# A change to a kernel

A Trainium2 kernel in Tile. Each change is traced through the code before it is run; then its result is given, and at the end why.

## The inputs

From the reference program:

~~~python
D_MODEL = 1024
BATCH = 1
SEQ = 2048
DEPTH = 1
CHUNK = 64
RWKV_HEADS = 16
RWKV_HEAD_DIM = 64
RWKV_WIDTH = RWKV_HEADS * RWKV_HEAD_DIM
DECAY_LORA = 64
ICLR_LORA = 64
S5_GROUPS = 32
S5_GROUP_DIM = 16
S5_WIDTH = S5_GROUPS * S5_GROUP_DIM
S5_STATE = 64
SHIFT_WIDTH = 3 * RWKV_WIDTH + DECAY_LORA + ICLR_LORA
IN_WIDTH = SHIFT_WIDTH + RWKV_WIDTH + 2 * S5_WIDTH + 2 * D_MODEL
SPLIT_POINTS = (SHIFT_WIDTH,
                SHIFT_WIDTH + RWKV_WIDTH,
                SHIFT_WIDTH + RWKV_WIDTH + S5_WIDTH,
                SHIFT_WIDTH + RWKV_WIDTH + 2 * S5_WIDTH,
                SHIFT_WIDTH + RWKV_WIDTH + 2 * S5_WIDTH + D_MODEL)
RWKV_SPLITS = (RWKV_WIDTH, 2 * RWKV_WIDTH, 3 * RWKV_WIDTH, 3 * RWKV_WIDTH + DECAY_LORA)
RMS_EPS = 1e-6
LNX_EPS = 64e-5
DT_MIN = 1e-3
DT_MAX = 1e-1
kernel_name = 'rwkv7_s5_gated_hybrid_block'
_first_inputs = setup_inputs
_narrow_inputs = setup_inputs
~~~

The reference program's inputs, by name, type and shape:

~~~text
x: float32 [1, 2048, 1024]
norm_g: float32 [1, 1024]
w_in: float32 [1, 1024, 7296]
mu_shift: float32 [1, 3200]
w0: float32 [1, 1024]
w_up: float32 [1, 64, 1024]
a0: float32 [1, 1024]
a_up: float32 [1, 64, 1024]
k_k: float32 [1, 1024]
k_a: float32 [1, 1024]
r_k: float32 [1, 16, 64]
lnx_g: float32 [1, 1024]
lnx_b: float32 [1, 1024]
lam_re: float32 [1, 32, 64]
lam_im: float32 [1, 32, 64]
log_dt: float32 [1, 32]
b_re: float32 [1, 32, 64, 16]
b_im: float32 [1, 32, 64, 16]
c_re: float32 [1, 32, 16, 64]
c_im: float32 [1, 32, 16, 64]
d_skip: float32 [1, 32, 16]
w_glu: float32 [1, 512, 1024]
b_glu: float32 [1, 1024]
p_a: float32 [1, 1024, 1024]
p_b: float32 [1, 512, 1024]
w_out: float32 [1, 1024, 1024]
final_g: float32 [1024]
~~~

## The kernel

This version passes the check below. Parts that the changes do not touch are left out, as marked.

~~~python
import math
from itertools import chain
from contextlib import ExitStack
import concourse.bass as bass
import concourse.tile as tile
from concourse import mybir
from concourse._compat import with_exitstack
from concourse.masks import make_identity
F32 = mybir.dt.float32
F32R = mybir.dt.float32r
AF = mybir.ActivationFunctionType
ALU = mybir.AluOpType
PSUM = bass.MemoryType.PSUM
DRAM = bass.MemoryType.DRAM
P = 128
T = 2048
D = 1024
NP = 8
TB = 512
NTB = T // TB
C = 64
NC = TB // C
G = 32
GB = 4
SC = 8
NCH = T // SC
EH = math.exp(-0.5)
MAGIC = 12582912.0
RATE = 7.0
SKIP = ()
SOLVE = 6
GAP = 4
LAG = 4
KEEP = 1
ALT = 2
LAG2 = 5
YJ = 28
P1 = 13
P2 = 21
TAIL = 1.3
# ... lines 41 to 43 left out
class Woven:
    def __init__(self, eng):
        self.eng, self.chain, self.due = eng, iter(()), 0
    def step(self):
        if self.due and next(self.chain, 0) == 0:
            self.due = 0
        self.due = max(self.due - 1, 0)
    def catch_up(self, left=0):
        while self.due > left:
            self.step()
    def __getattr__(self, name):
        f = getattr(self.eng, name)
        def call(*a, **kw):
            r = f(*a, **kw)
            self.step()
            return r
        return call
# ... lines 61 to 92 left out
):
# ... lines 94 to 100 left out
    const = ctx.enter_context(tc.tile_pool(name="const", bufs=1))
    wp = ctx.enter_context(tc.tile_pool(name="wp", bufs=2))
    psg = ctx.enter_context(tc.tile_pool(name="psg", bufs=2, space=PSUM))
    psm = ctx.enter_context(tc.tile_pool(name="psm", bufs=3, space=PSUM))
    dram = ctx.enter_context(tc.tile_pool(name="dram", bufs=1, space=DRAM))
    def dtile(name, shape):
        return dram.tile(shape, F32, tag=name, name=name)
# ... lines 108 to 115 left out
    def ctile(name, shape, dt=F32):
        return const.tile(shape, dt, tag=name, name=name)
# ... lines 118 to 120 left out
    ones = wp.tile([P, 4, P], F32, tag="raw", name="ones")[:, 0, :]
# ... lines 122 to 144 left out
    def params():
        prows = wp.tile([P, 4, P], F32, tag="raw", name="prows")[0:101, 0, :]
        o = 0
        for src, n in ((mu_shift, 25), (w0, 8), (a0, 8), (k_k, 8), (k_a, 8), (r_k, 8), (lnx_g, 8), (lnx_b, 8), (d_skip, 4), (b_glu, 8), (norm_g, 8)):
# ... lines 149 to 154 left out
        pps = psm.tile([P, 512], F32, tag="m", name="pps")
# ... lines 156 to 165 left out
    def mu(i):
        return prm[:, i:i + 1]
    def omm(i):
        return pd[:, i:i + 1]
    def col(base, i, tl=None):
        tl = prm if tl is None else tl
        return tl[:, base + i:base + i + 1]
    def dma_w(src, nk, name, alt=False):
        raws = []
        for a in range(0, nk, 4):
            if a and alt:
                raw = hp.tile([P, 4, P], F32, tag="xa", name=f"raw_{name}_{a}")
            else:
                raw = wp.tile([P, 4, P], F32, tag="raw", name=f"raw_{name}_{a}")
            pool.dma_start(out=raw, in_=src[a * P:(a + 4) * P, :].rearrange("(k p) c -> p k c", p=P))
            raws.append(raw)
        return raws
    rest_ = []
    def split_later(hi, lo, src):
        act.copy(hi, src)
        rest_.append(lambda: dve.tensor_tensor(out=lo, in0=src, in1=hi.bitcast(F32), op=ALU.subtract))
    def split_w(raw, name, later=False):
        hi = wp.tile([P, 4, P], F32R, tag="whi", bufs=3, name=f"whi_{name}")
        lo = wp.tile([P, 4, P], F32R, tag="wlo", bufs=3, name=f"wlo_{name}")
        (split_later if later else split)(hi, lo, raw)
        return hi, lo
    def load_w(src, nk, name):
        return [split_w(raw, f"{name}_{i}") for i, raw in enumerate(dma_w(src, nk, name))]
    def gemm_g(ps, w, xs, nk, n=2):
        xhi, xlo = xs
        for k in range(nk):
            hi, lo = w[k // 4]
            pe.matmul(ps, hi[:, k % 4, :], xhi[:, k, :], start=(k == 0), stop=False)
            pe.matmul(ps, hi[:, k % 4, :], xlo[:, k, :], start=False, stop=False)
            pe.matmul(ps, lo[:, k % 4, :], xhi[:, k, :], start=False, stop=(k == nk - 1))
            if k % n == n - 1:
                yield 3 * n
    def gemm(ps, w, xs, nk):
        for _ in gemm_g(ps, w, xs, nk):
            pass
    def split(hi, lo, src, scale=None):
        if scale is None:
            act.copy(hi, src)
            dve.tensor_tensor(out=lo, in0=src, in1=hi.bitcast(F32), op=ALU.subtract)
        else:
            act.activation(out=hi, in_=src, func=AF.Copy, scale=scale)
            dve.scalar_tensor_tensor(out=lo, in0=src, scalar=scale, in1=hi.bitcast(F32), op0=ALU.mult, op1=ALU.subtract)
    phr = ctx.enter_context(ExitStack())
    hp = phr.enter_context(tc.tile_pool(name="hp", bufs=2, side="right"))
    phz = ctx.enter_context(ExitStack())
    zp = phz.enter_context(tc.tile_pool(name="zp", bufs=3, side="right"))
    gp = phz.enter_context(tc.tile_pool(name="gp", bufs=2, side="right"))
    ph1 = ExitStack()
    if True:
        one = ph1.enter_context(tc.tile_pool(name="one", bufs=1))
        phu = ExitStack()
        u1 = phu.enter_context(tc.tile_pool(name="u1", bufs=1, side="right"))
        sm = ph1.enter_context(tc.tile_pool(name="sm", bufs=3))
        pst = phu.enter_context(tc.tile_pool(name="pst", bufs=2, space=PSUM))
        pso = phu.enter_context(tc.tile_pool(name="pso", bufs=1, space=PSUM))
        drx = ph1.enter_context(tc.tile_pool(name="drx", bufs=2, space=DRAM))
        carry = one.tile([P, 25], F32, tag="carry", name="carry")
        pool.memset(carry, 0.0)
        phup = ExitStack()
        up = phup.enter_context(tc.tile_pool(name="up", bufs=2))
        ust = up.tile([P, NP, C], F32, tag="ust", bufs=1, name="ust")
        pool.memset(ust, 0.0)
        HS = (slice(0, 64), slice(64, 128))
        def drain(g):
            for _ in g:
                pass
        selr = one.tile([P, 32], F32, tag="selr", name="selr")
# ... lines 238 to 240 left out
        onec = one.tile([P, 2], F32, tag="onec", name="onec")
# ... lines 242 to 244 left out
        def c3(t):
            return t.rearrange("p (c t) -> p c t", t=C)
        H, XW, XA, Z, GT, U = {}, {}, {}, {}, {}, {}
        def scaled(ss, xs):
            for xq in xs:
                dve.tensor_scalar(out=xq, in0=xq, scalar1=ss[:, 0:1], scalar2=None, op0=ALU.mult)
        def rstd(ss):
            dve.tensor_tensor(out=ss[:, 0:1], in0=ss[:, 0:1], in1=ss[:, 1:2], op=ALU.add)
            dve.tensor_scalar(out=ss[:, 0:1], in0=ss[:, 0:1], scalar1=1.0 / D, scalar2=1e-6, op0=ALU.mult, op1=ALU.add)
            pool.tensor_tensor(out=ss[:, 0:1], in0=ss[:, 0:1], in1=mhalf, op=ALU.pow)
        def turn(tb, j, q, xq):
            hhi, hlo = H[tb]
            ps = psm.tile([P, 4, P], F32, tag="m", name=f"tps_{tb}_{j}_{q}")
            for i in range(4):
                pe.transpose(ps[:, i, :], xq[:, i * P:(i + 1) * P], ident)
            for i in range(4):
                k = 4 * q + i
                hi, lo = hhi[:, k, j * P:(j + 1) * P], hlo[:, k, j * P:(j + 1) * P]
                act.activation(out=hi, in_=ps[:, i, :], func=AF.Copy, scale=col(93, k))
                rest_.append(lambda hi=hi, lo=lo, src=ps[:, i, :], k=k: dve.scalar_tensor_tensor(out=lo, in0=src, scalar=col(93, k), in1=hi.bitcast(F32), op0=ALU.mult, op1=ALU.subtract))
        def new_h(tb):
            H[tb] = tuple(hp.tile([P, 8, TB], F32R, tag=t_, name=f"{t_}{tb}") for t_ in ("hhi", "hlo"))
        def phase_a_early(tb):
            new_h(tb)
            xs, sss = {}, {}
            def load(j):
                for q in range(2):
                    xs[j, q] = zp.tile([P, TB], F32, tag="rk"[q], name=f"x_{tb}_{j}_{q}")
                    sp.dma_start(out=xs[j, q], in_=x[tb * TB + j * P:tb * TB + (j + 1) * P, 512 * q:512 * q + 512])
            def front(j):
                ss = sss[j] = sm.tile([P, 2], F32, tag="ss", name=f"ss_{tb}_{j}")
                for q in range(2):
                    junk = zp.tile([P, TB], F32, tag="v", bufs=4, name=f"junk_{tb}_{j}_{q}")
                    act.activation(out=junk, in_=xs[j, q], func=AF.Square, accum_out=ss[:, q:q + 1])
                rstd(ss)
            NJ = TB // P
            load(0)
            load(1)
            par = params()
            next(par)
            load(2)
            front(0)
            front(1)
            scaled(sss[0], (xs[0, 0], xs[0, 1]))
            drain(par)
            for j in range(NJ):
                if j + 1 < NJ:
                    scaled(sss[j + 1], (xs[j + 1, 0], xs[j + 1, 1]))
                if j + 2 < NJ:
                    front(j + 2)
                for q in range(2):
                    turn(tb, j, q, xs[j, q])
                    settle()
                if j + 3 < NJ:
                    load(j + 3)
                for q in range(2):
                    load_x(1, j, q)
        XL = {}
        def load_x(tb, j, q):
            if tb < NTB and j < TB // P:
                t0 = tb * TB + j * P
                if tb == 1 and j < 3:
                    pl, tag = u1, ("tha", "G", "kh", "eG", "y", "ysq")[2 * j + q]
                else:
                    pl, tag = gp, "xh"
                XL[tb, j, q] = pl.tile([P, TB], F32, tag=tag, name=f"x_{tb}_{j}_{q}")
                (sp if tb == 1 else pool).dma_start(out=XL[tb, j, q], in_=x[t0:t0 + P, 512 * q:512 * q + 512])
        SS = {}
        def square(tb, j, q):
            if tb == NTB:
                return None
            if q == 0:
                SS[tb, j] = sm.tile([P, 2], F32, tag="ss", name=f"ss_{tb}_{j}")
            ss = SS[tb, j]
            junk = psm.tile([P, 512], F32, tag="m", name=f"junk_{tb}_{j}_{q}")
            act.activation(out=junk, in_=XL[tb, j, q], func=AF.Square, accum_out=ss[:, q:q + 1])
            return ss
        def phase_a_second(tb):
            new_h(tb)
            def front(j):
                if j < TB // P:
                    for q in range(2):
                        ss = square(tb, j, q)
                    rstd(ss)
                    return ss
            ss = front(0)
            yield
            for j in range(TB // P):
                scaled(ss, (XL[tb, j, 0], XL[tb, j, 1]))
                yield
                yield
                turn(tb, j, 0, XL.pop((tb, j, 0)))
                yield
                turn(tb, j, 1, XL.pop((tb, j, 1)))
                ss = front(j + 1)
                yield
        def phase_a_late(tb):
            new_h(tb)
            if (tb, 0, 0) not in XL:
                for q in range(2):
                    load_x(tb, 0, q)
                yield
                yield
            if (tb, 0) not in SS:
                square(tb, 0, 0)
            for j in range(TB // P):
                nxt = (tb, j + 1) if j + 1 < TB // P else (tb + 1 if tb > 1 else NTB, 0)
                ss = square(tb, j, 1)
                rstd(ss)
                yield
                scaled(ss, (XL[tb, j, 0], XL[tb, j, 1]))
                yield
                for q in range(2):
                    turn(tb, j, q, XL.pop((tb, j, q)))
                    load_x(*nxt, q)
                    yield
                square(*nxt, 0)
                yield
        def shift(ps, dst, ci):
            act.activation(out=dst, in_=ps, func=AF.Copy, scale=omm(ci))
            def rest():
                dve.scalar_tensor_tensor(out=dst[:, 1:TB], in0=ps[:, 0:TB - 1], scalar=mu(ci), in1=dst[:, 1:TB], op0=ALU.mult, op1=ALU.add)
                dve.scalar_tensor_tensor(out=dst[:, 0:1], in0=carry[:, ci:ci + 1], scalar=mu(ci), in1=dst[:, 0:1], op0=ALU.mult, op1=ALU.add)
                act.copy(carry[:, ci:ci + 1], ps[:, TB - 1:TB])
            rest_.append(rest)
        late = []
        YA, YL = set(), set()
        DONE = dict(r=0, v=0)
        units = [(p, tb) for half in range(2) for p in range(NP) for tb in (2 * half, 2 * half + 1)]
        NU = len(units)
        def flush():
            for _ in range(len(late)):
                late.pop(0)()
        def settle():
            for _ in range(len(rest_)):
                rest_.pop(0)()
        class Job:
            def __init__(self, src, tbs, name, fin):
                self.src, self.tbs, self.name, self.fin = src, tbs, name, fin
                self.raws, self.w, self.bg, self.end, self.pre, self.need = None, [], None, None, None, None
                self.alt = False
            def dma(self):
                if self.raws is None:
                    self.raws = dma_w(self.src, 8, self.name, self.alt)
            def split(self, i):
                self.dma()
                while len(self.w) <= i:
                    self.w.append(split_w(self.raws[len(self.w)], f"{self.name}_{len(self.w)}", True))
            def run(self):
                pss = [psg.tile([P, TB], F32, tag="g", name=f"p{self.name}_{tb}") for tb in self.tbs]
                if self.pre:
                    self.pre()
                for a in range(2):
                    self.split(a)
                    hi, lo = self.w[a]
                    for i, tb in enumerate(self.tbs):
                        xhi, xlo = H[tb]
                        ps = pss[i]
                        for k in range(4):
                            kk_ = 4 * a + k
                            pe.matmul(ps, hi[:, k, :], xhi[:, kk_, :], start=(kk_ == 0), stop=False)
                            pe.matmul(ps, hi[:, k, :], xlo[:, kk_, :], start=False, stop=False)
                            pe.matmul(ps, lo[:, k, :], xhi[:, kk_, :], start=False, stop=(kk_ == 7))
                            if k == 1:
                                if self.bg:
                                    next(self.bg, None)
                                yield
                        if a == 1:
                            late.append(lambda tb=tb, ps=ps: self.fin(tb, ps))
                        if self.bg:
                            next(self.bg, None)
                        if self.end and a == 1 and tb == self.tbs[-1]:
                            for _ in self.end:
                                settle()
                        yield
        LEFT = [0]
        def stream(js):
            js = list(js)
            LEFT[0] = sum(4 * len(j.tbs) for j in js)
            js[0].split(1)
            settle()
            js[1].dma()
            lastbg = None
            for i, j in enumerate(js):
                nxt = js[i + 1] if i + 1 < len(js) else None
                nx2 = js[i + 2] if i + 2 < len(js) else None
                while j.need and not j.need():
                    flush()
                    settle()
                    if lastbg:
                        next(lastbg, None)
                    yield 1
                lastbg = j.bg
                ny = 4 * len(j.tbs)
                for y, _ in enumerate(j.run()):
                    if y == 0 and nx2 and nx2.alt and nxt.alt:
                        nx2.dma()
                    if y == ny // 4 and nxt:
                        nxt.split(0)
                    if y == ny - 2:
# ... lines 445 to 450 left out
                    yield
                    settle()
            flush()
            settle()
            flush()
            settle()
        def with_bg(js, g, gap, end=True):
            def spaced():
                for _ in g:
                    for _ in range(gap):
                        yield
            b = spaced()
            for j in js:
                j.bg = b
            if end:
                js[-1].end = b
            return js
        def lora(tbs):
            def fin(tb, ps):
                zl = gp.tile([P, TB], F32, tag="sq", name=f"zl{tb}")
                shift(ps, zl, 24)
                XW[tb] = hp.tile([P, TB], F32R, tag="xw", name=f"xw{tb}")
                XA[tb] = hp.tile([P, TB], F32R, tag="xa", name=f"xa{tb}")
                def more():
                    act.activation(out=zl[0:64], in_=zl[0:64], func=AF.Tanh)
                    act.copy(XA[tb][64:128], zl[64:128])
                    act.copy(XW[tb][0:64], zl[0:64])
                    def last():
                        dve.tensor_tensor(out=XA[tb][0:64], in0=zl[64:128], in1=XA[tb][64:128].bitcast(F32), op=ALU.subtract)
                        dve.tensor_tensor(out=XW[tb][64:128], in0=zl[0:64], in1=XW[tb][0:64].bitcast(F32), op=ALU.subtract)
                    rest_.append(last)
                late.append(more)
            j = Job(w_in[:, 3072:3200], tbs, f"lora{tbs[0]}", fin)
            j.need = lambda: tbs[0] < 2 or DONE["r"] > 12 + tbs[0]
            return [j]
        def rkv(p, tbs):
            jobs = []
            for i, key in enumerate(("r", "k", "v")):
                def fin(tb, ps, i=i, key=key):
                    dst = zp.tile([P, TB], F32, tag=key, bufs=4 if key == "v" else 3, name=f"z{key}{tb}_{p}")
                    shift(ps, dst, i * 8 + p)
                    rest_.append(lambda: Z.__setitem__((p, tb, key), dst))
                j = Job(w_in[:, i * D + p * P:i * D + (p + 1) * P], tbs, f"{key}{p}{tbs[0]}", fin)
                last = units.index((p, tbs[-1]))
                j.need = lambda key=key, last=last: last - (4 if key == "v" else 3) < DONE["v" if key == "v" else "r"]
                jobs.append(j)
            return jobs
        base = {"u": 4224, "ga": 3200, "gb": 4736, "ma": 5248, "mb": 6272}
        def extra(kind, i, tbs):
            c0 = base[kind] + i * P
            def fin(tb, ps):
                nm = f"{kind}{i}_{tb}"
                t = gp.tile([P, TB], F32, tag="sq", name="ex" + nm)
                if kind == "gb" or kind == "ga":
                    act.activation(out=t, in_=ps, func=AF.Tanh, scale=0.5)
                    def rest():
                        GA.add((kind, i, tb))
                        dve.scalar_tensor_tensor(out=t, in0=t, scalar=1.0, in1=ps, op0=ALU.add, op1=ALU.mult)
                        pool.dma_start(out=(gb_d if kind == "gb" else ga_d)[tb][i * P:(i + 1) * P, :], in_=t)
                    rest_.append(rest)
                elif kind == "u":
                    tv, pv_ = t.rearrange("p (s c) -> p s c", s=SC), ps.rearrange("p (c s) -> p s c", s=SC)
                    for s in range(SC):
                        act.copy(tv[:, SC - 1 - s, :], pv_[:, s, :])
                    pool.dma_start(out=us_d[i][:, :, tb * 64:(tb + 1) * 64], in_=t.rearrange("p (s c) -> p s c", s=SC))
                else:
                    act.activation(out=t, in_=ps, func=AF.Tanh, scale=0.5)
                    dst = sa_d if kind == "ma" else sb_d
                    pool.dma_start(out=dst[tb][i * P:(i + 1) * P, :], in_=t)
            return Job(w_in[:, c0:c0 + P], tbs, f"{kind}{i}{tbs[0]}", fin)
        def load_ya(tb):
            hhi = hp.tile([P, 8, TB], F32R, tag="hhi", name=f"yhi{tb}")
            hlo = hp.tile([P, 8, TB], F32R, tag="hlo", name=f"ylo{tb}")
            H[NTB + tb] = (hhi, hlo)
            raws = []
            for k in range(9):
                while k < 8 and (k, tb) not in YA:
                    yield
                if k < 8:
                    raws.append(gp.tile([P, TB], F32, tag="xh", name=f"yraw{tb}_{k}"))
# ... lines 531 to 540 left out
        def stage_a(m, tbs):
            sgs = {}
            def pre():
                for tb in tbs:
                    sgs[tb] = gp.tile([P, TB], F32, tag="sq", name=f"sg{m}_{tb}")
                    sp.dma_start(out=sgs[tb], in_=sa_d[tb][m * P:(m + 1) * P, :])
            def fin(key, ps):
                tb = key - NTB
                dve.scalar_tensor_tensor(out=sgs[tb], in0=sgs[tb], scalar=1.0, in1=ps, op0=ALU.add, op1=ALU.mult)
                sp.dma_start(out=pa_d[tb][m * P:(m + 1) * P, :], in_=sgs[tb])
            j = Job(p_a[:, m * P:(m + 1) * P], tuple(NTB + tb for tb in tbs), f"pa{m}_{tbs[0]}", fin)
            j.pre, j.alt = pre, 8 * tbs[0] + m >= ALT
            j.need = lambda: DONE["r"] == NU and all(tb in YL for tb in tbs)
            return j
        LW = {}
        GA = set()
        def lora_dma(p):
            lraw = wp.tile([P, 2, P], F32, tag="lraw", bufs=1, name=f"lraw_{p}_{len(LW)}")
            for i, src in enumerate((w_up, a_up)):
                for j in range(2):
                    sp.dma_start(out=lraw[64 * j:64 * j + 64, i, :], in_=src[0, :, p * P:(p + 1) * P])
            return lraw
        def lora_w(p, half, lraw):
            n = f"_{p}_{half}"
            lhi = wp.tile([P, 2, P], F32R, tag="lhi", bufs=1, name="lhi" + n)
            llo = wp.tile([P, P], F32R, tag="llo", bufs=1, name="llo" + n)
            act.copy(lhi, lraw)
            for j in range(2):
                dve.tensor_tensor(out=llo[HS[j]], in0=lraw[HS[j], j, :], in1=lhi[HS[j], j, :].bitcast(F32), op=ALU.subtract)
            LW[p, half] = (lhi, llo)
        def prep1(p, tb):
            n = f"_{p}_{tb}"
            r, k, v = Z[p, tb, "r"], Z[p, tb, "k"], Z.pop((p, tb, "v"))
            xw, xa = XW[tb], XA[tb]
            u = U[p, tb] = dict(v=v)
            lhi, llo = LW[p, tb // 2]
            psi = psm.tile([P, TB], F32, tag="m", name="psi" + n)
            pe.matmul(psi, lhi[:, 1, :], xa, start=True, stop=False)
            pe.matmul(psi, llo[64:128, :], xa[64:128, :], start=False, stop=True)
            th = u1.tile([P, TB], F32, tag="tha", name="tha" + n)
            act.activation(out=th, in_=psi, func=AF.Tanh, bias=col(33, p, pd), scale=0.5)
            psw = psm.tile([P, TB], F32, tag="m", name="psw" + n)
            pe.matmul(psw, lhi[:, 0, :], xw, start=True, stop=False)
            pe.matmul(psw, llo[0:64, :], xw[0:64, :], start=False, stop=True)
            g = u1.tile([P, TB], F32, tag="G", name="G" + n)
# ... lines 586 to 588 left out
            sq = gp.tile([P, TB], F32, tag="sq", name="sq" + n)
            kh = u1.tile([P, TB], F32, tag="kh", name="kh" + n)
# ... lines 591 to 596 left out
            eg = u1.tile([P, TB], F32, tag="eG", name="eG" + n)
# ... lines 598 to 601 left out
            pss = psm.tile([P, TB], F32, tag="m", name="pss" + n)
# ... lines 603 to 605 left out
            dd = sm.tile([P, NC], F32, tag="dd", name="dd" + n)
# ... lines 607 to 613 left out
            bk = u1.tile([P, NC, 3, C], F32, tag="BK", name="BK" + n)
# ... lines 615 to 620 left out
            dec = sm.tile([P, NC, 1], F32, tag="dec", name="dec" + n)
            dve.tensor_copy(dec, c3(eg)[:, :, C - 1:C])
            ar = up.tile([P, NC, 2 * C], F32, tag="AR", bufs=3, name="AR" + n)
# ... lines 624 to 630 left out
        def post1(p, tb):
            n = f"_{p}_{tb}"
            u = U[p, tb]
            po = u["po"]
            y = u1.tile([P, TB], F32, tag="y", name="y" + n)
            act.copy(y, po)
            u["y"] = y
        def post1b(p, tb):
            n = f"_{p}_{tb}"
            u = U[p, tb]
            sq = u1.tile([P, TB], F32, tag="ysq", name="ysq" + n)
            act.activation(out=sq, in_=u["y"], func=AF.Square)
            u["ysq"] = sq
            gt = GT[p, tb] = gp.tile([P, TB], F32, tag="gt", bufs=1, name="gt" + n)
            sp.dma_start(out=gt, in_=ga_d[tb][p * P:(p + 1) * P, :])
        def bcast2(dst, src):
            for h in range(2):
                sp.dma_start(out=dst[HS[h]], in_=src[h].partition_broadcast(64))
        def sums(a, b, i):
            ps = psm.tile([P, TB], F32, tag="m", name=f"sums{i}")
# ... lines 651 to 654 left out
            rows = u1.tile([P, TB], F32, tag="ysq", name=f"rows{i}")
            yield
            sd = drx.tile([4, TB], F32, tag="sd", name=f"sd{i}")
            sd2 = drx.tile([2, TB], F32, tag="sd2", name=f"sd2{i}")
# ... lines 659 to 664 left out
            if b:
                cmp_ = sm.tile([P, 8], F32, tag="cmp", name=f"cmp{i}")
                sp.dma_start(out=cmp_, in_=sd[0:2].rearrange("r (a b) -> (r a) b", b=8))
            if a:
                rkb = U[a]["rkb"] = u1.tile([P, TB], F32, tag="rkv", bufs=3, name=f"rkb{i}")
                bcast2(rkb, sd[2:4])
            yield
            if b:
# ... lines 673 to 675 left out
                rs = U[b]["rs"] = u1.tile([P, TB], F32, tag="ysq", name=f"rs{i}")
# ... lines 677 to 689 left out
            dve.scalar_tensor_tensor(out=y, in0=u["rkv"], scalar=col(73, p), in1=y, op0=ALU.add, op1=ALU.add)
# ... lines 691 to 697 left out
        def prep2(p, tb):
# ... lines 699 to 701 left out
            at = up.tile([P, NC, 2, 2 * C], F32, tag="AT", name="AT" + n)
            ld = drx.tile([2, 2, NC, 32, 32], F32, tag="ld", name="ld" + n)
            for c2 in range(NC // 4):
                pas = [psm.tile([P, 4, 2 * C], F32, tag="m", name=f"A{n}_{c2}_{h}") for h in range(2)]
# ... lines 706 to 723 left out
            ix = u1.tile([P, 32, 32], F32, tag="IX", name="IX" + n)
# ... lines 725 to 727 left out
            bt = up.tile([P, NC, 2, C], F32, tag="BT", name="BT" + n)
            for h in range(2):
                pb = psm.tile([P, NC, C], F32, tag="m", name=f"pb{n}_{h}")
# ... lines 731 to 734 left out
            su = up.tile([P, NC, P], F32, tag="SU", name="SU" + n)
            u.update(su=su, at=at, bt=bt)
            pv = psm.tile([P, NC, C], F32, tag="m", name="pv" + n)
# ... lines 738 to 745 left out
            rf = u1.tile([P, 8, 32], F32, tag="RF", name="RF" + n)
            tm = u1.tile([P, 8, 32], F32, tag="TM", name="TM" + n)
# ... lines 748 to 751 left out
            def solve():
                for s in range(31):
                    na, nt = s // 4 + 1, 31 - s
                    raw_dve.tensor_tensor(
                        out=tm[:, 0:na, 0:nt], in0=rf[:, 0:na, s:s + 1].to_broadcast([P, na, nt]),
                        in1=ix[:, s:s + 1, s + 1:32].to_broadcast([P, na, nt]), op=ALU.mult)
                    yield
                    raw_dve.tensor_tensor(out=rf[:, 0:na, s + 1:32], in0=rf[:, 0:na, s + 1:32], in1=tm[:, 0:na, 0:nt], op=ALU.add)
                    yield
# ... lines 761 to 767 left out
            rd = drx.tile([2, 2, NC, 8, 4, 32], F32, tag="rd", name="rd" + n)
# ... lines 769 to 771 left out
            r64 = up.tile([P, NC, C], F32, tag="R64", name="R64" + n)
# ... lines 773 to 780 left out
            t11 = u1.tile([P, NC, 32], F32, tag="TM", name="T11" + n)
            zt = u1.tile([P, NC, 32], F32, tag="RF", name="ZT" + n)
# ... lines 783 to 785 left out
            pz = psm.tile([P, TB], F32, tag="m", name="pz" + n)
# ... lines 787 to 796 left out
            pr = psm.tile([P, TB], F32, tag="m", name="pr" + n)
# ... lines 798 to 805 left out
        def scan(p, tb):
# ... lines 807 to 809 left out
            po = u["po"] = pso.tile([P, TB], F32, tag="o", name="po" + n)
            for c in range(NC):
                dec = decs[:, c, :]
                cur = su[:, c, :]
                px = pst.tile([P, 512], F32, tag="st", name=f"px{n}_{c}")
                for h in range(2):
                    pe.matmul(px[HS[h], 0:C], at[:, c, h, 0:C], cur[:, HS[h]], start=True, stop=True)
                rh = sm.tile([P, C], F32, tag="rh", name=f"rh{n}_{c}")
                dve.tensor_copy(rh, px[:, 0:C])
                us = sm.tile([P, C], F32, tag="us", name=f"us{n}_{c}")
# ... lines 820 to 825 left out
                pu = pst.tile([P, 512], F32, tag="st", name=f"pu{n}_{c}")
# ... lines 827 to 831 left out
                pn = pst.tile([P, 512], F32, tag="st", name=f"pn{n}_{c}")
# ... lines 833 to 845 left out
        MU, AD, SU = ALU.mult, ALU.add, ALU.subtract
        S5 = {}
        def tt(o_, a, b, op):
            dve.tensor_tensor(out=o_, in0=a, in1=b, op=op)
        def ts(o_, a, s1, op0, s2=None, op1=None):
            if op1 is None:
                dve.tensor_scalar(out=o_, in0=a, scalar1=s1, scalar2=None, op0=op0)
            else:
                dve.tensor_scalar(out=o_, in0=a, scalar1=s1, scalar2=s2, op0=op0, op1=op1)
        def s5_setup():
            pages = {}
            def st(name, shape=None, tag=None):
                shape = shape or [P, G]
                n = math.prod(shape[1:])
                key = tag or "r"
                pg = pages.get(key)
                if pg is None or pg[1] + n > TB:
                    pg = pages[key] = [zp.tile([P, TB], F32, tag=key, bufs=4 if key == "v" else 3, name="s5_" + name), 0]
                t_ = pg[0][:, pg[1]:pg[1] + n]
                pg[1] += n
                if len(shape) == 2:
                    return t_
                return t_.rearrange("p (a b) -> p a b", b=shape[2]) if len(shape) == 3 else t_.rearrange("p (a b c) -> p a b c", b=shape[2], c=shape[3])
            lam = u1.tile([G, 2, 2, C], F32, tag="kh", name="lamrows")
# ... lines 870 to 889 left out
            for i, t_ in enumerate((lr, li)):
                ps = psm.tile([P, 512], F32, tag="m", name=f"lamps{i}")
# ... lines 892 to 897 left out
            x1 = u1.tile([P, G, 16], F32, tag="tha", name="x1")
            x2 = u1.tile([P, G, 16], F32, tag="G", name="x2")
            tb3 = u1.tile([P, G, 16], F32, tag="eG", name="tb3")
# ... lines 901 to 944 left out
            def cmul(dr, di, ar_, ai_, br_, bi_, tmp):
                tt(dr, ar_, br_, MU)
                tt(tmp, ai_, bi_, MU)
                tt(di, ar_, bi_, MU)
                tt(dr, dr, tmp, SU)
                yield
                tt(tmp, ai_, br_, MU)
                tt(di, di, tmp, AD)
                yield
# ... lines 954 to 970 left out
            HG = G // 2
# ... lines 972 to 978 left out
            def unit(r, i):
                tt(f1, r, r, MU)
                tt(f2, i, i, MU)
                tt(f1, f1, f2, AD)
                yield
                ts(f1, f1, -0.5, MU, 1.5, AD)
                tt(r, r, f1, MU)
                tt(i, i, f1, MU)
                yield
# ... lines 988 to 1030 left out
            for i, cr in enumerate(crs):
                for a in range(4):
                    ps = psm.tile([P, 512], F32, tag="m", name=f"cps{i}_{a}")
# ... lines 1034 to 1046 left out
            def bc(f):
                return f.unsqueeze(2).to_broadcast([P, G, 16])
# ... lines 1049 to 1060 left out
        def s5_run(gm):
            ph2 = ExitStack()
            s1 = ph2.enter_context(tc.tile_pool(name="s5c", bufs=1))
            sa = ph2.enter_context(tc.tile_pool(name="s5a", bufs=2))
# ... lines 1065 to 1067 left out
            NB = G // GB
            sel = s1.tile([P, SC, P], F32, tag="sel", name="sel")
            CE, CW, TB_ = {}, {}, {}
            pps_ = [s1.tile([P, NCH + 1], F32, tag=f"pp{i}", name=f"pp{i}") for i in range(2)]
            for t_ in pps_:
                dve.memset(t_[:, 0:1], 0.0)
            def tables_e(B):
                cw = s1.tile([P, 2, GB, NCH + 1], F32, tag="cw", name=f"cw{B}")
# ... lines 1076 to 1080 left out
                while m < NCH:
# ... lines 1082 to 1085 left out
                    tmp = s1.tile([P, 2, GB, NCH // 2], F32, tag="cwt", name=f"cwt{B}_{m}")
# ... lines 1087 to 1106 left out
            def spread(b):
                ce = CE[b] = sb.tile([P, 2, GB, NCH + 1], F32, tag="ce", name=f"ce{b}")
                for j in range(2):
                    sp.dma_start(out=ce[HS[j]], in_=CW[b // 2][HS[b % 2]])
            TM_ = {}
            def tables_m(b):
# ... lines 1113 to 1115 left out
                def pw(t_, lo_):
                    return t_[:, lo_:lo_ + SC, gs].rearrange("p s g -> p g s").unsqueeze(2).to_broadcast(shp)
                def cf(t_):
                    return t_[:, gs, :].unsqueeze(3).to_broadcast(shp)
                def comb(dst, lo_, c_a, c_b):
                    tmp = s1.tile(shp, F32, tag="tmp", name=f"tmp{n}_{lo_}")
                    tt(dst, pw(plr, lo_), cf(c_a), MU)
                    yield
                    tt(tmp, pw(pli, lo_), cf(c_b), MU)
                    yield
                    tt(dst, dst, tmp, AD)
                    yield
                ur_ = sa.tile([P, GB, NCH], F32, tag="uR", name="uR" + n)
                r0 = 64 * (b % 2)
                sp.dma_start(out=ur_, in_=us_d[b // 2][r0:r0 + 64].rearrange("(g h) s c -> (h s) g c", h=16))
                i1 = s1.tile(shp, F32, tag="i1", name="i1" + n)
# ... lines 1132 to 1134 left out
                kps = psm.tile([P, GB, 16], F32, tag="m", name="kps" + n)
                for g in range(GB):
                    pe.matmul(kps[:, g, :], i1[:, g].rearrange("p h s -> p (h s)"), cst1[:, GB * b + g, :], start=True, stop=True)
                ps = (psk or psm).tile([P, GB, P], F32, tag="m", name="mps" + n)
# ... lines 1139 to 1141 left out
                m1 = sa.tile([P, GB, P], F32, tag="m1", name="m1" + n)
                m2 = sa.tile([P, GB, P], F32, tag="m2", name="m2" + n)
# ... lines 1144 to 1146 left out
                ks = s1.tile([P, GB, 16], F32, tag="ks", name="ks" + n)
# ... lines 1148 to 1150 left out
                o1 = sb.tile(shp, F32, tag="o1", name="o1" + n)
                o2 = sb.tile(shp, F32, tag="o2", name="o2" + n)
                yield from comb(o1, 1, cst1, cst2)
                tps = (psk or psm).tile([P, SC, GB, 16], F32, tag="m", name="tps" + n)
# ... lines 1155 to 1160 left out
                tk = sb.tile(shp, F32, tag="tk", name="tk" + n)
# ... lines 1162 to 1165 left out
            def head(j):
                b, g = divmod(j, GB)
                m1, m2, ur_ = TM_[b]
                px = PX[j] = psm.tile([P, 2, NCH], F32, tag="m", name=f"px{j}")
                pe.matmul(px[:, 0, :], m1[:, g, :], ur_[:, g, :], start=True, stop=True)
                pe.matmul(px[:, 1, :], m2[:, g, :], ur_[:, g, :], start=True, stop=True)
            def middle(j):
# ... lines 1173 to 1175 left out
                xx = sb.tile([P, 2, NCH], F32, tag="xx", name=f"xx{j}")
# ... lines 1177 to 1185 left out
                yy = sb.tile([P, 2, NCH], F32, tag="yy", name=f"yy{j}")
# ... lines 1187 to 1189 left out
            def tail(j):
                b, g = divmod(j, GB)
                o1, o2, tk, ur_ = TB_[b]
                if j % 2 == 0:
                    PY[j // 2] = psy.tile([P, 2, NCH], F32, tag="y", name=f"py{j}")
                py = PY[j // 2][:, j % 2, :]
                ya_, yb_ = PX2.pop(j)
                pe.matmul(py, tk[:, g].rearrange("p k t -> p (k t)"), ur_[:, g, :], start=True, stop=False)
                pe.matmul(py, o1[:, g].rearrange("p k t -> p (k t)"), ya_, start=False, stop=False)
                pe.matmul(py, o2[:, g].rearrange("p k t -> p (k t)"), yb_, start=False, stop=True)
            def gelu(j):
                b, g = divmod(2 * j, GB)
                yo = hp.tile([P, 2, NCH], F32, tag="xw", name=f"yo{j}")
                act.activation(out=yo, in_=PY.pop(j), func=AF.Gelu_apprx_tanh)
                r0 = 64 * (b % 2) + 16 * g
                if b >= NB - 2:
                    for i in range(2):
                        sp.dma_start(out=YR3[0][r0 + 16 * i:r0 + 16 * i + 16, :], in_=yo[:, i, 0:TB // SC])
                sp.dma_start(out=ys_d[b // 2][r0:r0 + 32].rearrange("(g h) s c -> (h s) g c", h=16), in_=yo)
            def until(g_, done, b):
                while b not in done:
                    next(g_)
# ... lines 1212 to 1228 left out
            sb = phz.enter_context(tc.tile_pool(name="s5b", bufs=2, side="right"))
            psy = ph2.enter_context(tc.tile_pool(name="psy", bufs=2, space=PSUM))
            psk = ph2.enter_context(tc.tile_pool(name="psk", bufs=1, space=PSUM))
# ... lines 1232 to 1242 left out
            YR3.append(gp.tile([P, TB], F32, tag="gt", bufs=1, name="ysraw0_3"))
            for j in range(G + 3):
# ... lines 1245 to 1251 left out
                for step in range(5):
# ... lines 1253 to 1259 left out
                    if step == 3:
                        if g == 0 and b + 1 < NB and b:
                            drain(tm)
                            tm = tables_m(b + 1)
                        if g == 0 and b % 2 == 0 and b + 2 < NB:
                            te = tables_e(b // 2 + 1)
                    next(tm, None)
                    next(te, None)
                    settle()
                    if j >= YJ and step in (0, 4):
                        next(ys0, None)
                    if step == 4 and 1 <= j <= G and (j - 1) % 2:
                        gelu((j - 1) // 2)
                    credit += rate
                    while credit >= 1 and LEFT[0] > KEEP:
                        credit -= 1
                        next(gm, None)
            while LEFT[0] > KEEP:
                next(gm)
            drain(ys0)
            ph2.close()
        units = [(p, tb) for half in range(2) for p in range(NP) for tb in (2 * half, 2 * half + 1)]
        NU = len(units)
# ... lines 1283 to 1285 left out
        rest = rest[1:]
        for q, m in zip(range(4, 8), (2, 3, 2, 3)):
            exs += [("ga", q)] + rest[:m]
            rest = rest[m:]
        exs += rest
        h0, h1 = (0, 1), (2, 3)
        jobs = []
        it = iter(exs)
        def take(n, tbs):
            return [extra(*next(it), tbs) for _ in range(n)]
        pro = with_bg(lora((0,)) + rkv(0, (0,)), phase_a_second(1), 1) + lora((1,)) + rkv(0, (1,))
        pro2 = take(1, h0) + rkv(1, h0)
        for q, ne in zip(range(2, 8), (4, 4, 4, 5, 4, 4)):
            jobs += take(ne, h0) + rkv(q, h0)
        xs = list(it)
        jobs += [extra(*e, (0,)) for e in xs]
        jobs += with_bg([extra(*e, (1,)) for e in xs], phase_a_late(2), 1)
        it = iter(exs)
        e0 = next(it)
        jobs += with_bg(lora((2,)) + rkv(0, (2,)) + [extra(*e0, (2,))], phase_a_late(3), 1) + lora((3,)) + rkv(0, (3,)) + [extra(*e0, (3,))]
        for q, ne in zip(range(1, 8), (2, 4, 4, 4, 4, 4, 4)):
            jobs += take(ne, h1) + rkv(q, h1)
        xs = list(it)
        ns = 3
        jobs += [extra(*e, h1) for e in xs[:-ns]]
        jobs += [extra(*e, (2,)) for e in xs[-ns:]]
        jobs += with_bg([extra(*e, (3,)) for e in xs[-ns:]], load_ya(0), 1, False)
        jobs += with_bg([stage_a(m, (0,)) for m in range(8)], load_ya(1), 1, False)
        late_jobs = [stage_a(m, (1,)) for m in range(8)]
        jobs += with_bg(late_jobs, load_ya(2), 1, False)
        jobs += with_bg([stage_a(m, (2,)) for m in range(8)], load_ya(3), 1, False)
        jobs += [stage_a(m, (3,)) for m in range(8)]
        ph3 = ctx.enter_context(ExitStack())
        YS, YR3 = {}, []
        def load_ys(tb, ks):
            if tb not in YS:
                if tb:
                    YS[tb] = [e0.tile([P, 4, TB], F32R, tag="ys" + t_, name=f"ys{t_}{tb}") for t_ in ("hi", "lo")]
                else:
                    YS[tb] = [hp.tile([P, 8, TB], F32R, tag="h" + t_, name=f"ys{t_}{tb}") for t_ in ("hi", "lo")]
            hi, lo = YS[tb]
            for k in ks:
                if k == 3 and tb == 0:
                    raw = YR3[0]
                elif tb:
                    raw = e0.tile([P, TB], F32, tag="ysr", bufs=2, name=f"ysraw{tb}_{k}")
                else:
                    raw = gp.tile([P, TB], F32, tag="xh", name=f"ysraw{tb}_{k}")
                if k < 3 or tb:
                    sp.dma_start(out=raw.rearrange("p (s c) -> p s c", s=SC), in_=ys_d[k][:, :, tb * 64:(tb + 1) * 64])
                yield
                split(hi[:, k, :].rearrange("p (c s) -> p c s", s=SC), lo[:, k, :].rearrange("p (c s) -> p c s", s=SC), raw.rearrange("p (s c) -> p c s", s=SC))
                yield
        def load_4(src, name, i):
            pl, tag = ((e3, "raw"), (wp, "raw"), (hp, "xa"))[i]
            raw = pl.tile([P, 4, P], F32, tag=tag, bufs=2, name=f"raw_{name}")
            pool.dma_start(out=raw, in_=src.rearrange("(k p) c -> p k c", p=P))
            return raw
        WG = {}
        def load_glu(h, m, tb):
            if (h, m, tb) not in WG:
                c0 = 512 * (h - 1) + m * P
                WG[h, m, tb] = load_4(w_glu[:, c0:c0 + P], f"glu{h}{m}_{tb}", h % 2 if tb or m > 1 else 1 + (m + h) % 2)
            return WG[h, m, tb]
        with tc.manual_schedule():
# ... lines 1351 to 1430 left out
            e3 = ph3.enter_context(tc.tile_pool(name="e3", bufs=2))
            e0 = ph3.enter_context(tc.tile_pool(name="e0", bufs=1))
# ... lines 1433 to 1441 left out
    if True:
        e2 = ph3.enter_context(tc.tile_pool(name="e2", bufs=2))
        e1 = ph3.enter_context(tc.tile_pool(name="e1", bufs=1))
        pso = ph3.enter_context(tc.tile_pool(name="psout", bufs=1, space=PSUM))
        for tb in range(NTB):
# ... lines 1447 to 1449 left out
            gb = e1.tile([P, 4, TB], F32, tag="gbl", name=f"gbl{tb}")
            sp.dma_start(out=gb, in_=gb_d[tb].rearrange("(k p) t -> p k t", p=P))
            bhi = e1.tile([P, 4, TB], F32R, tag="ybhi", name=f"ybhi{tb}")
            blo = e1.tile([P, 4, TB], F32R, tag="yblo", name=f"yblo{tb}")
            for m in range(4):
                w = [split_w(load_glu(2, m, tb), f"glu2{m}_{tb}")]
                ps = psg.tile([P, TB], F32, tag="g", name=f"pg2{m}_{tb}")
                gemm(ps, w, (hi, lo), 4)
                th = e2.tile([P, TB], F32, tag="gth", name=f"g2th{m}_{tb}")
# ... lines 1459 to 1461 left out
                ps = psg.tile([P, TB], F32, tag="g", name=f"pg1{m}_{tb}")
# ... lines 1463 to 1465 left out
            if tb == 0:
                phr.close()
                wo = ph3.enter_context(tc.tile_pool(name="wo", bufs=1))
                fgb = wo.tile([P, D], F32, tag="fgb", name="fgb")
                sp.dma_start(out=fgb, in_=final_g.partition_broadcast(P))
                whi = wo.tile([P, 8, D], F32R, tag="wohi", name="wohi")
                wlo = wo.tile([P, 8, D], F32R, tag="wolo", name="wolo")
                for k in range(8):
                    raw = e2.tile([P, 8, P], F32, tag="xres", name=f"woraw{k}")
# ... lines 1475 to 1477 left out
            mhi = e1.tile([P, 8, TB], F32R, tag="mhi", name=f"mhi{tb}")
            mlo = e1.tile([P, 8, TB], F32R, tag="mlo", name=f"mlo{tb}")
            for m in range(8):
                w = [split_w(load_4(p_b[:, m * P:(m + 1) * P], f"pb{m}_{tb}", m % 2), f"pb{m}_{tb}")]
                ps = psg.tile([P, TB], F32, tag="g", name=f"ppb{m}_{tb}")
                gemm(ps, w, (bhi, blo), 4)
                sg = e2.tile([P, TB], F32, tag="sgb", name=f"sgb{m}_{tb}")
                sp.dma_start(out=sg, in_=sb_d[tb][m * P:(m + 1) * P, :])
                pa = e2.tile([P, TB], F32, tag="pal", name=f"pal{m}_{tb}")
# ... lines 1487 to 1490 left out
            for j in range(TB // P):
                t0 = tb * TB + j * P
                js = slice(j * P, (j + 1) * P)
                xt = e2.tile([P, D], F32, tag="xres", name=f"xres{tb}_{j}")
                sp.dma_start(out=xt, in_=x[t0:t0 + P, :])
                for q in range(2):
                    ps = pso.tile([P, TB], F32, tag=f"out{q}", name=f"pout{tb}_{j}_{q}")
# ... lines 1498 to 1503 left out
                sq = e2.tile([P, D], F32, tag="osq", bufs=1, name=f"osq{tb}_{j}")
                ss = e2.tile([P, 1], F32, tag="oss", name=f"oss{tb}_{j}")
# ... lines 1506 to 1510 left out
_INS = ['x', 'norm_g', 'w_in', 'mu_shift', 'w0', 'w_up', 'a0', 'a_up', 'k_k', 'k_a', 'r_k', 'lnx_g', 'lnx_b',
        'lam_re', 'lam_im', 'log_dt', 'b_re', 'b_im', 'c_re', 'c_im', 'd_skip', 'w_glu', 'b_glu', 'p_a', 'p_b',
        'w_out', 'final_g']
_OUTS = [((1, 2048, 1024), 'float32')]
def kernel(**inputs):
# ... lines 1516 to 1522 left out
    for name in _INS:
        a = _np.ascontiguousarray(inputs[name])
        arrays[f"in_{name}_dram"] = a
        args.append(nc.dram_tensor(f"in_{name}_dram", a.shape, _mybir.dt.from_np(a.dtype), kind="ExternalInput").ap())
    for i, (shape, dtype) in enumerate(_OUTS):
        dt = _mybir.dt.from_np(_np.dtype(dtype))
        args.append(nc.dram_tensor(f"out_{i}_dram", shape, dt, kind="ExternalOutput").ap())
# ... lines 1530 to 1535 left out
~~~

## The check

Each version is built for the chip and then run in the instruction-level simulator with its race detector on. The run must end, and the outputs must be finite and agree with the reference within bounds. A version can fail by a data race, a semaphore race, a deadlock, NaN or inf, wrong values, a read of memory that it has not written, or a refusal by the build. The simulator fills memory that was never written with NaN and refuses most reads of bytes that still belong to an earlier tile. Tile gives a tile its slot at its first write; tiles of one tag take their slots in the order in which the code first writes them, while other ready work may be reordered; a deadlock over slots is found when the kernel is built.

## Change 1, to the kernel above

~~~diff
--- before.py
+++ after.py
@@ -32,6 +32,8 @@
 GAP = 4
 LAG = 4
 KEEP = 1
+SLOW = 1
+NE0 = 2
 ALT = 2
 LAG2 = 5
 YJ = 28
@@ -261,7 +263,7 @@
                 k = 4 * q + i
                 hi, lo = hhi[:, k, j * P:(j + 1) * P], hlo[:, k, j * P:(j + 1) * P]
                 act.activation(out=hi, in_=ps[:, i, :], func=AF.Copy, scale=col(93, k))
-                rest_.append(lambda hi=hi, lo=lo, src=ps[:, i, :], k=k: dve.scalar_tensor_tensor(out=lo, in0=src, scalar=col(93, k), in1=hi.bitcast(F32), op0=ALU.mult, op1=ALU.subtract))
+                (slow_ if tb > 1 else rest_).append(lambda hi=hi, lo=lo, src=ps[:, i, :], k=k: dve.scalar_tensor_tensor(out=lo, in0=src, scalar=col(93, k), in1=hi.bitcast(F32), op0=ALU.mult, op1=ALU.subtract))
         def new_h(tb):
             H[tb] = tuple(hp.tile([P, 8, TB], F32R, tag=t_, name=f"{t_}{tb}") for t_ in ("hhi", "hlo"))
         def phase_a_early(tb):
@@ -367,7 +369,7 @@
                 dve.scalar_tensor_tensor(out=dst[:, 0:1], in0=carry[:, ci:ci + 1], scalar=mu(ci), in1=dst[:, 0:1], op0=ALU.mult, op1=ALU.add)
                 act.copy(carry[:, ci:ci + 1], ps[:, TB - 1:TB])
             rest_.append(rest)
-        late = []
+        late, slow_ = [], []
         YA, YL = set(), set()
         DONE = dict(r=0, v=0)
         units = [(p, tb) for half in range(2) for p in range(NP) for tb in (2 * half, 2 * half + 1)]
@@ -378,6 +380,8 @@
         def settle():
             for _ in range(len(rest_)):
                 rest_.pop(0)()
+            for _ in range(min(SLOW, len(slow_))):
+                slow_.pop(0)()
         class Job:
             def __init__(self, src, tbs, name, fin):
                 self.src, self.tbs, self.name, self.fin = src, tbs, name, fin
@@ -415,6 +419,8 @@
                             next(self.bg, None)
                         if self.end and a == 1 and tb == self.tbs[-1]:
                             for _ in self.end:
+                                settle()
+                            while slow_:
                                 settle()
                         yield
         LEFT = [0]
@@ -1295,15 +1301,15 @@
             return [extra(*next(it), tbs) for _ in range(n)]
         pro = with_bg(lora((0,)) + rkv(0, (0,)), phase_a_second(1), 1) + lora((1,)) + rkv(0, (1,))
         pro2 = take(1, h0) + rkv(1, h0)
-        for q, ne in zip(range(2, 8), (4, 4, 4, 5, 4, 4)):
+        for q, ne in zip(range(2, 8), (4, 4, 5, 4, 4, 4)):
             jobs += take(ne, h0) + rkv(q, h0)
         xs = list(it)
         jobs += [extra(*e, (0,)) for e in xs]
         jobs += with_bg([extra(*e, (1,)) for e in xs], phase_a_late(2), 1)
         it = iter(exs)
-        e0 = next(it)
-        jobs += with_bg(lora((2,)) + rkv(0, (2,)) + [extra(*e0, (2,))], phase_a_late(3), 1) + lora((3,)) + rkv(0, (3,)) + [extra(*e0, (3,))]
-        for q, ne in zip(range(1, 8), (2, 4, 4, 4, 4, 4, 4)):
+        e0 = [next(it) for _ in range(NE0)]
+        jobs += with_bg(lora((2,)) + rkv(0, (2,)) + [extra(*e, (2,)) for e in e0], phase_a_late(3), 1) + lora((3,)) + rkv(0, (3,)) + [extra(*e, (3,)) for e in e0]
+        for q, ne in zip(range(1, 8), (3 - NE0, 4, 4, 4, 4, 4, 4)):
             jobs += take(ne, h1) + rkv(q, h1)
         xs = list(it)
         ns = 3
~~~

### Trace

1. The diff, hunk by hunk.
 - Constants: `SLOW = 1` and `NE0 = 2` are added.
 - `turn`: the deferred DVE write of `lo` goes to `slow_` when `tb > 1`, else to `rest_`. It reads `ps` (pool psm, tag "m", 3 slots) and `hi`, and writes a slice of `hlo`.
 - `late, slow_ = [], []`: a new list is created.
 - `settle`: after all of `rest_` it runs at most one `slow_` item.
 - `Job.run`: after the `end` drain, `while slow_: settle()` is added.
 - First half: the extras counts `(4,4,4,5,4,4)` become `(4,4,5,4,4,4)`.
 - Second half: `e0` becomes a list of two extras, and the first `take` falls from 2 to `3 - NE0`, which is 1.

2. Name binding: `turn` is defined above `late, slow_`. Is `slow_` unbound when it is called? The call needs `phase_a_early(0)` to have started at run time. If that call sat before the assignment, `tb > 1` would be false for tb = 0 and only `rest_` would be evaluated. tb 2 and 3 run only from jobs, which are built far below the assignment. The name is a closure variable of the same function. Closed by `late, slow_ = [], []`.

3. Late binding in the lambda: `hi`, `lo`, `src` and `k` are defaults, so an item popped many steps later still uses its own slices. `col(93, k)` reads `prm`, a constant column. The operand kinds are unchanged: one PSUM tensor input (`src`), one SBUF input (`hi`), and an SBUF output. The Trainium skill's PSUM page allows VectorE at most one tensor input from PSUM, and this keeps to it.

4. Are all of H[2]'s `lo` slices written before the first read under that name? The writer set is 4 blocks j × 2 q × 4 = 32 items. The jobs carrying `phase_a_late(2)` are `[extra(*e, (1,)) for e in xs]`, which read H[1]. The last one has `end`; at a == 1 and tb == tbs[-1] it drains the generator and then executes `while slow_: settle()`. Each pass pops one item, so the loop ends with an empty list. Only after that does `lora((2,))` issue `pe.matmul(ps, hi[:, k, :], xlo[:, kk_, :], ...)` on H[2]. Every write of `hlo` therefore precedes its read in code, and Tile orders the engines from that. Closed.

5. The same for H[3]. The group is `lora((2,)) + rkv(0,(2,))` plus two extras on (2,), six jobs in all; the last one, an extra, holds `end`. `lora((3,))` follows and reads H[3]. Closed by the same loop. `nxt.split(0)` and `js[1].dma()` touch weights only, so running ahead does not reach H.

6. Slot reuse of `hhi`/`hlo` (hp, 2 slots): H[2] takes H[0]'s slot. H[0]'s last readers are `[extra(*e, (0,)) for e in xs]`, before the jobs that start `phase_a_late(2)`. H[3] takes H[1]'s slot, last read by the (1,) extras, again earlier. `load_ya(0)` comes later, when `slow_` is empty. A delayed `lo` write can only lengthen its own tile's life, and it ends before the tile after next is written.

7. PSUM residence is the main change. With gap 1, one `next(bg)` advances `phase_a_late` one step, and the printed `yield` / `settle()` of `stream` pops one slow item per step. Per j there are five steps and eight items.
 - j = 0: turn q0 appends 4; after one settle 3 are left.
 - turn q1 appends 4 (7); after settle 6.
 - `square(*nxt, 0)` names a psm junk tile, the third "m" tile; after settle 5.
 - j = 1: `square(tb, 1, 1)` names a fourth "m" tile while one reader of the q0 tile is not yet in code.
 - At j = 3 the surplus has grown. With exactly one settle per step, about 32 − 20 = 12 items stay for the last loop.
 Extra settles by the driver are in lines left out (run of the main loop), so the true backlog cannot be formed.

8. Can that backlog form a cycle? The ACT write of the fourth tile needs the slot of tile q0, which needs its last `scalar_tensor_tensor`. In the same step `rstd(ss)` on DVE needs that ACT result, and stands before the remaining slow item in code. If DVE were held to code order, this would close a cycle. The slow item itself needs only `hi` and `ps` (both complete after `act.activation`) and a free `lo` range; it depends on neither the junk tile nor `rstd`. By the stated scheduling rule, tiles of one tag keep their first-write order, while ready work may be reordered. The slow item is ready and is not a first write of a later "m" tile, so it can go ahead of `rstd` and release the slot. The first write of each `hlo` tile also waits only on old readers, shown complete in step 6.

9. The doubt that stays: the main flow sits under `with tc.manual_schedule():`, whose effect on that freedom is not shown. If it pins each engine's queue to code order, step 8's cycle is real unless the hidden driver settles often enough. The driver's own "m" tiles (`psi`, `psw`, the `A` tiles) would raise the pressure further. The printed lines do not decide this.

10. Data hazards on the delayed read: tile q0's bytes in PSUM could be overwritten only by a later tile given its slot. Release waits for all accessors, the late DVE read included, so there is no early reuse. ACT and DVE reads of the same bank are ordered through `hi`: the DVE op reads the `hi` slice that the ACT op wrote. An ACT op on slice i+1 against the DVE op on slice i shares the bank. Tile serializes a same-bank pair of two engines within a tensor. Closed.

11. Woven: `self.step()` runs after each DVE call and pops the solve chain if `due`. Moving a DVE op moves where a solve step falls, but `due` counts calls and `catch_up` drains the rest. The added op touches neither `rf` nor `tm`. Closed.

12. Extras counts: the old first-half sum is 25 and the new one is 25. The fifth extra moves one group earlier, before `rkv(4)` instead of `rkv(5)`, so a `ga` job is never later than before. In the second half, 1 + 2 = 3 before against 2 + 1 = 3 now, so the later takes give the same extras. `e0` names each of two extras once for (2,) and once for (3,), so every DRAM block is still written once. The global `it` is consumed in the same order, and the later `xs` is identical.

13. Waiting in `stream`: `lora((2,))` has `need` of `DONE["r"] > 14`. While unmet it settles, advances `lastbg` and yields, and that old generator is exhausted. `rkv(0,(2,))` for "r" needs 16 − 3 < DONE, which earlier units reach without tb 2 data. Two extras before `lora((3,))` only delay unit (0, 3), and no earlier unit reads its results. There is no cycle in code order.

14. Weighing: values, coverage and slot lifetimes hold. The riskiest new access is the late DVE read of `ps[:, i, :]` with three "m" slots. It closes for data by tile release and for completeness by `while slow_: settle()`. A slot deadlock found at build is the one possible fault, and it depends on lines and builder behaviour not printed. The forecast leans to a pass, with deadlock as the alternative.

Verdict before the run: it passes the check (chance of passing: 62 in 100).

### Result

The version deadlocked.

~~~text
DeadlockException: Deadlock detected!
Tile A_7_1_1_1_12035 (needed by I-12037, InstMatmult from kernel.py::715) is waiting for a slot of tag 'm' of pool 'psm' (bufs=3); all of that tag's slots are held by A_7_1_1_0_12034, tps_3_0_0_11950, tps_3_0_1_12012.
If the tiles on a line above must be live at the same time, raise bufs= for their tag or give some of them another tag.
  line 1536, in kernel: with _tile.TileContext(nc) as tc:
~~~

## Trying a fix

Step 9 named this fault. `tps_3_0_0_11950` and `tps_3_0_1_12012` still await reads queued in `slow_`; with `A_7_1_1_0_12034` they fill `bufs=3`, so `A_7_1_1_1_12035`, first written by I-12037, waits. Requests for "m" tiles must first issue the queued readers.

~~~diff
--- before.py
+++ after.py
@@ -257,4 +257,5 @@
         def turn(tb, j, q, xq):
             hhi, hlo = H[tb]
+            free_m()
             ps = psm.tile([P, 4, P], F32, tag="m", name=f"tps_{tb}_{j}_{q}")
             for i in range(4):
@@ -319,4 +320,5 @@
                 SS[tb, j] = sm.tile([P, 2], F32, tag="ss", name=f"ss_{tb}_{j}")
             ss = SS[tb, j]
+            free_m()
             junk = psm.tile([P, 512], F32, tag="m", name=f"junk_{tb}_{j}_{q}")
             act.activation(out=junk, in_=XL[tb, j, q], func=AF.Square, accum_out=ss[:, q:q + 1])
@@ -382,4 +384,7 @@
                 rest_.pop(0)()
             for _ in range(min(SLOW, len(slow_))):
+                slow_.pop(0)()
+        def free_m():
+            while slow_:
                 slow_.pop(0)()
         class Job:
@@ -581,4 +586,5 @@
             u = U[p, tb] = dict(v=v)
             lhi, llo = LW[p, tb // 2]
+            free_m()
             psi = psm.tile([P, TB], F32, tag="m", name="psi" + n)
             pe.matmul(psi, lhi[:, 1, :], xa, start=True, stop=False)
@@ -586,4 +592,5 @@
             th = u1.tile([P, TB], F32, tag="tha", name="tha" + n)
             act.activation(out=th, in_=psi, func=AF.Tanh, bias=col(33, p, pd), scale=0.5)
+            free_m()
             psw = psm.tile([P, TB], F32, tag="m", name="psw" + n)
             pe.matmul(psw, lhi[:, 0, :], xw, start=True, stop=False)
@@ -606,4 +613,5 @@
             act.activation(out=en, in_=g, func=AF.Exp, scale=-1.0)
             yield
+            free_m()
             pss = psm.tile([P, TB], F32, tag="m", name="pss" + n)
             for c in range(NC // 2):
@@ -654,4 +662,5 @@
                 sp.dma_start(out=dst[HS[h]], in_=src[h].partition_broadcast(64))
         def sums(a, b, i):
+            free_m()
             ps = psm.tile([P, TB], F32, tag="m", name=f"sums{i}")
             if b:
@@ -709,4 +718,5 @@
             ld = drx.tile([2, 2, NC, 32, 32], F32, tag="ld", name="ld" + n)
             for c2 in range(NC // 4):
+                free_m()
                 pas = [psm.tile([P, 4, 2 * C], F32, tag="m", name=f"A{n}_{c2}_{h}") for h in range(2)]
                 for i in range(4):
@@ -734,4 +744,5 @@
             bt = up.tile([P, NC, 2, C], F32, tag="BT", name="BT" + n)
             for h in range(2):
+                free_m()
                 pb = psm.tile([P, NC, C], F32, tag="m", name=f"pb{n}_{h}")
                 for c in range(NC):
@@ -741,4 +752,5 @@
             su = up.tile([P, NC, P], F32, tag="SU", name="SU" + n)
             u.update(su=su, at=at, bt=bt)
+            free_m()
             pv = psm.tile([P, NC, C], F32, tag="m", name="pv" + n)
             for c in range(NC):
@@ -790,4 +802,5 @@
                 dve.transpose(t11[64 * h:64 * h + 32], r64[64 * h:64 * h + 32, :, 0:32])
                 yield
+            free_m()
             pz = psm.tile([P, TB], F32, tag="m", name="pz" + n)
             for c in range(NC):
@@ -801,4 +814,5 @@
                 act.copy(at[HS[h], :, h, 0:C], ar[HS[h], :, 0:C])
             yield
+            free_m()
             pr = psm.tile([P, TB], F32, tag="m", name="pr" + n)
             for c in range(NC):
~~~

After the patch, `turn`, `square` and the unit code issue every read deferred in `slow_` before they request another "m" tile. One unread `tps` tile then fits beside an `A` pair in three slots, and pacing by `SLOW` survives between requests. Risks are a tile requested early but first written after a later turn, a shifted step of the woven chain, and a second fault in the moved extras; none looks strong enough to outweigh a pass. Chance of passing: 76 in 100.

The patched version passed the check.

The pass confirms that emitting the queued reads before later "m" requests cures the slot deadlock; the patched version was not run on a chip. No run tested each of the eleven `free_m()` calls alone, so "must first issue" is not proven for every request. The try said that step 9 named this fault; step 9 named step 8's cycle, and gave the `A` tiles only as added pressure. Where a request finds items queued, `free_m()` empties the list at once, which gives up much of the spreading that `SLOW = 1` was to bring: with one settle per step, three of the four reads of a q0 tile are emitted together before the q1 tile is requested. The change otherwise stands.

## Why change 1 failed

A slot returns only after all accessors of its tile, so a reader that is still queued in a Python list keeps its PSUM tile live. The rule comes from Tile's release of a tile, which depends on every accessor. Before the change the reads of `turn` sat in `rest_`, and a single `settle` emitted all four.

On a chip. The build stops while the instructions are being ordered, so no program exists and nothing reaches a chip.

The trace in hindsight. Step 8 went wrong: "The slow item is ready and is not a first write of a later "m" tile, so it can go ahead of `rstd` and release the slot." It assumed free reordering on DVE, though the printed `with tc.manual_schedule():` made that doubtful. What that line does is not printed; that it keeps a later read from going ahead of the waiting `A` tile is inferred from the deadlock. Step 9 saw the doubt and left it undecided; step 14 still leaned to a pass. Step 8's premise that the fourth tile "needs the slot of tile q0" is also false: no printed line reads the junk tile of `square`, so the slot of the first junk tile returns after its `activation` and the fourth tile can take it. Step 9's claim that this cycle is real if the queues are pinned to code order falls with it.

Step 7 looked for the fourth claim at the junk tile of `square`, while the `pas` line, which claims two "m" tiles at once, supplied it. Its figure of 12 items left is also miscounted on its own condition of one settle per step: the first two settles of j = 0 find nothing to pop, so 18 of the 32 are popped and 14 stay. Settles by the driver are in lines left out, so the true backlog is not known.

Step 6 called a delayed write harmless because it "can only lengthen its own tile's life", which holds for `hlo` but not for the PSUM source that the same item keeps.

Step 14 listed a slot deadlock as the one possible fault, which was the outcome.

To carry over. When a change defers the last reader of a tile from a small shared pool, count that tile as live until the deferred reader is emitted, and add the tiles that interleaved code claims under the same tag, pairs made together included. Do not count on reordering to release the slot where the kernel schedules manually.
